# A change to a kernel

A Trainium2 kernel in Tile. Each change is traced through the code before it is run; then its result is given, and at the end why.

## The inputs

From the reference program:

~~~python
D_MODEL = 2048
BATCH = 1
SEQ = 256
DEPTH = 2
CTX_LEN = 256
GRID_W = 64
D_MIX = D_MODEL
HEAD_DIM = 128
ATTN_W = D_MIX // 2
N_HEADS = ATTN_W // HEAD_DIM
N_KV_HEADS = 2
GQA_GROUP = N_HEADS // N_KV_HEADS
KV_W = N_KV_HEADS * HEAD_DIM
POOL_W = D_MIX // 4
POOL_WINDOWS = (2, 4, 8, 16)
POOL_GROUPS = len(POOL_WINDOWS)
POOL_GC = POOL_W // POOL_GROUPS
FOURIER_W = D_MIX - ATTN_W - POOL_W
FOURIER_GROUPS = 4
FOURIER_GC = FOURIER_W // FOURIER_GROUPS
OFF_Q = 0
OFF_K = OFF_Q + ATTN_W
OFF_V = OFF_K + KV_W
OFF_POOL = OFF_V + KV_W
OFF_FOURIER = OFF_POOL + POOL_W
OFF_GATE = OFF_FOURIER + FOURIER_W
IN_W = OFF_GATE + D_MIX
Q_BLOCK = 128
ROPE_THETA = 10000.0
AXIS_ROT = HEAD_DIM // 2
EPS = 1e-6
DEPTH_2 = 1
D_MIX_2 = D_MODEL
GM_WIDTH = D_MIX_2 // 2
LRU_WIDTH = D_MIX_2 - GM_WIDTH
CHUNK = 128
GM_HEADS = 8
GM_HEAD_DIM = GM_WIDTH // GM_HEADS
LRU_HEADS = 8
LRU_BLOCK = LRU_WIDTH // LRU_HEADS
LRU_CONV = 4
LRU_C = 8.0
FFN_MULT = 3
D_FF = FFN_MULT * D_MODEL
def setup_inputs(seed=0):
    out = dict(first_inputs(seed))
    for name, value in second_inputs(seed + 1).items():
        if name != "x":
            out[name + "_2"] = value
    return out
def setup_inputs(seed=0):
    import zlib
    import numpy as np
    out = dict(_drawn_inputs(seed))
    spreads = {}
    factors = {'ctx': 3.182,
     'ada_b': 5.725,
     'norm_g': 8.0,
     'q_norm_g': 8.0,
     'k_norm_g': 8.0,
     'pool_scale': 8.0,
     'gm_v_g_2': 3.728,
     'gm_v_b_2': 21.489,
     'lru_ba_2': 24.499,
     'lru_bx_2': 8.0,
     'ffn_conv_b_2': 4.719}
    for name, (base, spread) in spreads.items():
        noise = np.random.default_rng([zlib.crc32(name.encode()), seed]).standard_normal(out[name].shape)
        drawn = base * np.exp(spread * noise) if base else spread * noise
        out[name] = __import__('jax').numpy.asarray(drawn.astype(out[name].dtype))
    for name, factor in factors.items():
        out[name] = (out[name] * factor).astype(out[name].dtype)
    return out
~~~

## The kernel

This version passes the check below. Parts that the changes do not touch are left out, as marked.

~~~python
from collections import deque
from contextlib import ExitStack, nullcontext
from functools import partial
import concourse.bass as bass
import concourse.tile as tile
from concourse import mybir
F32 = mybir.dt.float32
F32R = mybir.dt.float32r
AF = mybir.ActivationFunctionType
ALU = mybir.AluOpType
AX = mybir.AxisListType
PSUM = bass.MemoryType.PSUM
DRAM = bass.MemoryType.DRAM
P = 128
D = 2048
KT = D // P
NX = 256
NT = 512
IN_W = 4608
DFF = 6144
EPS = 1e-6
LN_EPS = 1e-5
WINDOWS = (2, 4, 8, 16)
def f(ap):
    return ap.bitcast(F32)
class Kern:
    def __init__(self, ctx, tc, a, out):
        self.tc, self.nc, self.a, self.out = tc, tc.nc, a, out
        self.pg = ctx.enter_context(tc.tile_pool(name="pg", bufs=1))
        self.ps = ctx.enter_context(tc.tile_pool(name="ps", bufs=1, space=PSUM))
        self.dr = ctx.enter_context(tc.tile_pool(name="dr", bufs=1, space=DRAM))
        self.q_slot = 0
        self.halves = {}
        self.queue, self.active = deque(), []
        self.slot, self.start_rate, self.start_acc, self.spent = 0, 0.5, 0.0, 0.0
        self.nacc = 0
        self.late = self.hot = False
    def A(self, name, dt=F32, shape=(P, 512)):
        return self.pg.tile(list(shape), dt, tag="A", bufs=48, name=name)
    def B(self, name, dt=F32, shape=(P, 512)):
        return self.pg.tile(list(shape), dt, tag="B", bufs=12, name=name)
    def C(self, name, dt=F32, shape=(P, 512)):
        return self.pg.tile(list(shape), dt, tag="C", bufs=8, name=name)
    def S(self, name, dt=F32, shape=(P, 512)):
        return self.pg.tile(list(shape), dt, tag="S", bufs=7, name=name)
    def half(self, name, i):
        if i % 2 == 0:
            self.halves[name] = self.C(name)
        return self.halves[name][:, (i % 2) * 256:(i % 2 + 1) * 256]
    def E(self, name, shape=(P, 512)):
        return self.pg.tile(list(shape), F32, tag="E", bufs=2, name=name)
    def one(self, name, shape, dt=F32, bufs=1):
        return self.pg.tile(list(shape), dt, tag=name, bufs=bufs, name=name)
    def small(self, name, shape):
        return self.pg.tile(list(shape), F32, tag="sm%d" % shape[-1], bufs=6 if shape[-1] < 64 else 2, name=name)
    BANKS = {"acc": 4, "misc": 3, "ada": 1}
    def bank(self, tag, name):
        return self.ps.tile([P, 512], F32, tag=tag, bufs=self.BANKS[tag], name=name)
    def accs(self, n, ring=None):
        if ring is None:
            ring = ["acc"] * 4 + (["ada"] if self.late else [])
        r = [self.bank(ring[(self.nacc + i) % len(ring)], "acc") for i in range(n)]
        self.nacc += n
        return r
    def misc(self, name="misc"):
        return self.bank("misc", name)
    def _issue(self, kind, src, nk, width):
        if kind == "page":
            raw = self.B("apage")
        else:
            raw = self.pg.tile([P, 1024], F32, tag="wraw", bufs=5, name="wraw")
        dst = raw[:, :width]
        if nk > 1:
            dst = dst.rearrange("p (k c) -> p k c", k=nk)
            src = src.rearrange("(k p) c -> p k c", p=P)
        self.nc.sync.dma_start(dst, src)
        return raw
    def _split(self, raw, width):
        hi = self.pg.tile([P, 1024], F32R, tag="whi", bufs=3, name="whi")
        lo = self.pg.tile([P, 1024], F32R, tag="wlo", bufs=3, name="wlo")
        with self.tc.high_priority() if self.hot else nullcontext():
            self.split(hi[:, :width], lo[:, :width], raw[:, :width])
        return hi, lo
    def execute(self, steps, ahead=3):
        plan = [r for st in steps for r in st[0]]
        ready = []
        p = nsplit = live = 0
        for reqs, fn in steps:
            n = len(reqs)
            if not n:
                fn()
                continue
            while len(ready) < min(len(plan), p + n + max(ahead, 2 * n)):
                ready.append(self._issue(*plan[len(ready)]))
            while nsplit < len(ready) and (plan[nsplit][0] != "w" or live < 3):
                if plan[nsplit][0] == "w":
                    ready[nsplit] = self._split(ready[nsplit], plan[nsplit][3])
# ... lines 98 to 104 left out
        self.flush()
    def defer(self, fn, *args):
        self.queue.append((fn, args))
    def rate(self, r):
        self.start_rate, self.start_acc = r, 0.0
    def _advance(self, item):
        try:
            item[0] = self.slot + next(item[1])
        except StopIteration:
            self.active.remove(item)
    def tick(self):
        self.slot += 1
        for item in list(self.active):
            if item[0] <= self.slot:
                self._advance(item)
        self.start_acc = min(self.start_acc + self.start_rate, 4.0)
        while self.start_acc >= 1.0 and self.queue and len(self.active) < 4:
            self.start_acc -= 1.0
            fn, args = self.queue.popleft()
            g = fn(*args)
            if g is not None:
# ... lines 126 to 128 left out
    def flush(self):
        self.until(lambda: not (self.queue or self.active))
    def until(self, cond):
        for _ in range(10000):
            if cond():
                return
            self.tick()
        raise RuntimeError("tasks that never end")
    def spend(self, us):
        self.spent += us
        while self.spent >= 1.25:
            self.spent -= 1.25
            self.tick()
    @staticmethod
    def mix_in(main, bg, first=0, per=1.0):
        out, bg, acc = [], list(bg), 0.0
        for i, st in enumerate(main):
            out.append(st)
            if i >= first:
                acc += per
                while acc >= 1.0 and bg:
                    out.append(bg.pop(0))
                    acc -= 1.0
        return out, bg
    def chunks(self, ncols, ks):
        kc = 1024 // ncols
        return [ks[i:i + kc] for i in range(0, len(ks), kc)]
    def req(self, w, c0, ncols, ch):
        return "w", w[ch[0] * P:(ch[-1] + 1) * P, c0:c0 + ncols], len(ch), len(ch) * ncols
    def mm3(self, out, lhi, llo, rhi, rlo, start, stop):
        mm = self.nc.tensor.matmul
        mm(out, lhi, rhi, start=start, stop=False)
        mm(out, lhi, rlo, start=False, stop=False)
        mm(out, llo, rhi, start=False, stop=stop)
    def proj_steps(self, w, c0, ncols, ks, body, merge):
        chs = self.chunks(ncols, ks)
        groups = [[ch] for ch in chs[:-merge]] + [chs[-merge:]]
        def step(i, chs, *ws):
            terms = [(k, kk * ncols, hi, lo) for ch, (hi, lo) in zip(chs, ws) for kk, k in enumerate(ch)]
            body(terms, i == 0, i == len(groups) - 1)
        return [([self.req(w, c0, ncols, ch) for ch in g], partial(step, i, g)) for i, g in enumerate(groups)]
    def proj_fm(self, w, c0, ncols, ks, hi, lo, n, evac, tags=None, merge=None):
        per = 512 // n
        nt = ncols // P
        banks = []
        def body(terms, first, last):
            if first:
                banks.extend(self.accs(nt // per, tags))
            for t in range(nt):
                b, i = divmod(t, per)
                dst = banks[b][:, i * n:(i + 1) * n]
                for x, (k, o, whi, wlo) in enumerate(terms):
                    cs = slice(o + t * P, o + (t + 1) * P)
                    self.mm3(dst, whi[:, cs], wlo[:, cs], hi(k), lo(k), first and x == 0 and i == 0,
                             last and x == len(terms) - 1 and i == per - 1)
                if last and i == per - 1:
                    evac(b, banks[b])
                self.spend(len(terms) * 3 * n / 2400.0)
        return self.proj_steps(w, c0, ncols, ks, body, merge or (2 if ncols == 1024 and tags is None else 1))
    def proj_tm(self, w, c0, ncols, ks, hi, lo, ntok, evac, tags=None, merge=None):
        nh = ncols // 512
        banks = []
        def body(terms, first, last):
            if first:
                banks.extend(self.accs(nh * ntok, tags))
            for h in range(nh):
                for t in range(ntok):
                    ps = banks[h * ntok + t]
                    for x, (k, o, whi, wlo) in enumerate(terms):
                        cs = slice(o + h * 512, o + (h + 1) * 512)
                        self.mm3(ps, hi(k)[:, t * P:(t + 1) * P], lo(k)[:, t * P:(t + 1) * P], whi[:, cs], wlo[:, cs],
                                 first and x == 0, last and x == len(terms) - 1)
                    if last:
                        evac(t, h, ps)
                    self.spend(len(terms) * 3 * 512 / 2400.0)
        return self.proj_steps(w, c0, ncols, ks, body, merge or (2 if ncols == 1024 and tags is None else 1))
    def split(self, hi, lo, src):
        self.nc.scalar.copy(hi, src)
        self.nc.vector.tensor_tensor(lo, src, f(hi), ALU.subtract)
    def ada_round(self, l, f0, n):
        w = self.a["ada_w"]
        kp = 512 // n
        kc = max(2, kp)
        st = {}
        def step(k0, *ws):
            nc = self.nc
            if k0 == 0:
                st["ps"] = self.bank("ada", "ada_ps")
            for kk in range(0, kc, 2):
                for j in range(4):
                    k = kk + j // 2
                    o = k % kp * n
                    nc.tensor.matmul(st["ps"][32 * j:32 * j + 32, :n], self.cstat[:, k0 + k, :],
                                     ws[k // kp * 2 + j % 2][:, o:o + n],
                                     start=k0 + kk == 0, stop=k0 + kk == KT - 2, tile_position=(0, 32 * j))
            if k0 + kc == KT:
                self.ada_sb = self.S("ada_sb")
                nc.scalar.copy(self.ada_sb[:, :n], st["ps"][:, :n])
        return [([("page", w[l, k * P:(k + kp) * P, c0:c0 + n], kp, 512)
                  for k in range(k0, k0 + kc, kp) for c0 in (f0, D + f0)], partial(step, k0)) for k0 in range(0, KT, kc)]
    def ada_finish(self, l, f0, n):
        nc = self.nc
        nb = n // P
        sb = self.ada_sb
        tp = self.misc("ada_t")
        for b in range(nb):
            nc.tensor.transpose(tp[:, b * P:(b + 1) * P], sb[:, b * P:(b + 1) * P], self.ident)
        tv = tp[:, :n].rearrange("p (b j m) -> p b j m", b=nb, m=32)
        ad = self.ad[l]
        t0 = f0 // P
        for i in range(2):
            s = slice(i * KT + t0, i * KT + t0 + nb)
            nc.vector.tensor_tensor(ad[:, s, :], tv[:, :, i, 0:2],
                                    self.adab[l][:, s].unsqueeze(2).to_broadcast([P, nb, 2]), ALU.add)
# ... lines 243 to 246 left out
    def ada_span(self, l, c0, nm):
        w = self.a["ada_w"]
        acc = []
        def step(k0, wt):
            nc = self.nc
            if k0 == 0:
                acc.append(self.E("acc0"))
                if nm == 2:
                    acc.append(self.bank("ada", "acc1"))
            for k in (k0, k0 + 1):
                x = wt[:, (k - k0) * 512:(k - k0 + 1) * 512]
                for m in range(nm):
                    cm = self.silu_c[:, m * 16 + k:m * 16 + k + 1]
                    if k == 0:
                        nc.vector.tensor_scalar(acc[m], x, cm, None, ALU.mult)
                    else:
                        nc.vector.scalar_tensor_tensor(acc[m], x, cm, acc[m], ALU.mult, ALU.add)
            if k0 == KT - 2:
                sums = []
                for m in range(nm):
                    sums.append(self.S("ada_acc"))
                    nc.scalar.copy(sums[m], acc[m])
                self.defer(self.ada_sum, l, c0, sums)
        return [([("raw", w[l, k * P:(k + 2) * P, c0:c0 + 512], 2, 1024)],
                 partial(step, k)) for k in range(0, KT, 2)]
    def ada_sum(self, l, c0, sums):
# ... lines 273 to 276 left out
        ps = self.misc("ada_ps")
# ... lines 278 to 288 left out
        t0 = c0 // P
        bias = self.adab[l][:, t0:t0 + 4].rearrange("p (j b) -> p b j", j=2)
        for m in range(nm):
            o = ad[:, t0:t0 + 4, m].rearrange("p (j b) -> p b j", j=2)
            nc.vector.tensor_tensor(o, tv[:, :, 2 * m:2 * m + 2, 0], bias, ALU.add)
        if 16 <= t0 < 32:
            ng = self.col("norm_g", l * 16 + t0 - 16, 4).unsqueeze(2).to_broadcast([P, 4, 2])
            nc.vector.scalar_tensor_tensor(self.gs[l][:, t0 - 16:t0 - 12, :], ad[:, t0:t0 + 4, :], 1.0, ng,
                                           ALU.add, ALU.mult)
    def col(self, name, i0=0, n=1):
        o = self.cmap[name] + i0
        return self.cols[:, o:o + n]
    def setup(self):
# ... lines 302 to 319 left out
        self.silu_c = th
        self.cstat = self.E("cstat", shape=(P, KT, 32))
        nc.vector.memset(self.cstat, 0.0)
        for m in range(2):
# ... lines 324 to 329 left out
    def columns(self, q, group):
        for _ in self.columns_later(q, group):
            pass
# ... lines 333 to 347 left out
    def dft_consts(self):
        nc, a = self.nc, self.a
        q = nc.gpsimd
        self.cn = self.C("cn", shape=(P, 2, 256))
        self.sn = self.C("sn", shape=(P, 2, 256))
        self.rcnt = self.one("rcnt", [P, 4, 16])
        self.ccsc = self.C("ccsc", shape=(P, 256))
        q.dma_start(self.ccsc, a["k_ccsc"])
        q.dma_start(self.rcnt, a["k_rcnt"].partition_broadcast(P))
        q.dma_start(self.cn, a["k_cn"].rearrange("(t p) m -> p t m", p=P))
        q.dma_start(self.sn, a["k_sn"].rearrange("(t p) m -> p t m", p=P))
    def setup_late(self):
# ... lines 360 to 370 left out
        for g in groups:
            self.defer(self.columns_later, q, g)
    def rope_consts(self, l):
        nc, a = self.nc, self.a
        q = nc.gpsimd
# ... lines 376 to 381 left out
        for n, sc in (("q", scale), ("k", 1.0)):
# ... lines 383 to 394 left out
            self.tab[n], self.gb[n] = t, g
    def mix_consts(self, l):
        nc, a = self.nc, self.a
        q = nc.gpsimd
# ... lines 399 to 415 left out
    def rstd_small(self, out, ss, n):
        nc = self.nc
        nc.vector.tensor_scalar(out, ss, 1.0 / n, EPS, ALU.mult, ALU.add)
        nc.gpsimd.tensor_tensor(out, out, self.nhalf[:, :out.shape[-1]], ALU.pow)
    def token_sums(self, sq, nt):
        s = self.misc("ssum")
        for t in range(nt):
            self.nc.tensor.matmul(s[:, t:t + 1], sq[:, t * P:(t + 1) * P], self.ones[:, 0:1], start=True, stop=True)
        return s[:, :nt]
    def rstd_col(self, sq, nt, n):
        s = self.token_sums(sq, nt)
        col = self.small("rs_col", (P, 4))[:, :nt]
        self.rstd_small(col, s, n)
        return col
    def rstd_tokens(self, sq, nt, n):
        return self.bcast_cols(self.rstd_col(sq, nt, n), nt)
    def bcast_cols(self, col, nt):
        nc = self.nc
        r = self.misc("rbc")
        for t in range(nt):
            b = self.small("bcw", (P, P))
            if t % 2:
                nc.scalar.activation(b, self.ident, AF.Copy, scale=col[:, t:t + 1])
            else:
                nc.vector.tensor_scalar(b, self.ident, col[:, t:t + 1], None, ALU.mult)
            nc.tensor.matmul(r[:, t * P:(t + 1) * P], self.ones, b, start=True, stop=True)
        return r
    def load_x(self):
        nc, a = self.nc, self.a
        xs = (a["x"][0], a["ctx"][0])
        ssp = self.one("ssp", [P, 4, 4])
        rs = self.one("rs0", [P, 4])
        xt = [[], [], [], []]
        for j in range(4):
            for t in range(4):
                x = self.A("xt")
                nc.sync.dma_start(x, xs[t // 2][(t % 2) * P:(t % 2 + 1) * P, j * 512:(j + 1) * 512])
                junk = self.S("junk")
                nc.scalar.activation(junk, x, AF.Square, accum_out=ssp[:, t, j:j + 1])
                xt[j].append(x)
        for k in range(KT):
            tp = self.misc("xT")
            for t in range(4):
                nc.tensor.transpose(tp[:, t * P:(t + 1) * P], xt[k // 4][t][:, k % 4 * P:(k % 4 + 1) * P], self.ident)
            self.xT.append(self.A("xT"))
            nc.vector.tensor_copy(self.xT[k], tp)
        ss = self.one("ss0", [P, 4])
        nc.vector.tensor_reduce(ss, ssp, axis=AX.X, op=ALU.add)
        self.rstd_small(rs, ss, D)
        rb = self.bcast_cols(rs, 4)
        self.rb0 = self.E("rb0")
        nc.scalar.copy(self.rb0, rb)
    def h_layer0(self, k):
        hi, lo = self.A("hhi", F32R), self.A("hlo", F32R)
        for m in range(2):
            s = slice(m * 256, (m + 1) * 256)
            self.modulate(0, k, m, self.rb0[:, s], hi[:, s], lo[:, s])
        self.h.append((hi, lo))
    def modulate(self, l, k, m, rb, hi, lo):
        nc = self.nc
        y = self.S("xn")
        sh = self.ad[l][:, k, m:m + 1]
        nc.vector.scalar_tensor_tensor(y[:, :256], self.xT[k][:, m * 256:(m + 1) * 256], self.gs[l][:, k, m:m + 1], rb,
                                       ALU.mult, ALU.mult)
        nc.scalar.activation(hi, y[:, :256], AF.Identity, bias=sh)
        nc.vector.scalar_tensor_tensor(lo, y[:, :256], sh, f(hi), ALU.add, ALU.subtract)
    def end_startup(self):
        self.hot = True
        self.in_order.__exit__(None, None, None)
    def spill_x(self, ks):
        if 0 in ks:
            self.xd = self.dr.tile([D, NT], F32, name="xd")
        dep = mybir.DependencyInfo(mybir.DependencyClass.Sync, mybir.DependencyReason.DATA)
        for k in ks:
            ins = self.nc.sync.dma_start(self.xd[k * P:(k + 1) * P, :], self.xT[k])
            self.tc.add_manual_dep(getattr(ins, "ins", ins), self.fin, dep, reason="after the startup's loads")
    def Q(self, name):
        return self.A(name) if self.l == 0 else self.B(name)
    def qk_post(self, n, t, y, nh):
        nc = self.nc
        w = nh * P
        z = self.S("qz")
        yv = y[:, :w].rearrange("p (h d) -> p h d", h=nh)
        zv = z[:, :w].rearrange("p (h d) -> p h d", h=nh)
        nc.scalar.activation(z[:, :w], y[:, :w], AF.Square)
        ss = self.small("qss", (P, 4))[:, :nh]
        nc.vector.tensor_reduce(ss, zv, axis=AX.X, op=ALU.add)
        rs = self.small("qrs", (P, 4))[:, :nh]
        self.rstd_small(rs, ss, P)
        nc.vector.tensor_tensor(yv, yv, rs.unsqueeze(2).to_broadcast([P, nh, P]), ALU.mult)
        if t >= 2:
            nc.gpsimd.tensor_tensor(yv, yv, self.gb[n].unsqueeze(1).to_broadcast([P, nh, P]), ALU.mult)
            return
        tab = self.tab[n]
        z5 = z[:, :w].rearrange("p (h x s i) -> p h x s i", h=nh, x=2, s=2)
        y5 = y[:, :w].rearrange("p (h x s i) -> p h x s i", h=nh, x=2, s=2)
        sv = tab[:, 1, t].rearrange("p (x s i) -> p x s i", x=2, s=2)
        for s in range(2):
            nc.vector.tensor_tensor(z5[:, :, :, s, :], y5[:, :, :, 1 - s, :],
                                    sv[:, :, s, :].unsqueeze(1).to_broadcast([P, nh, 2, 32]), ALU.mult)
        nc.vector.tensor_tensor(yv, yv, tab[:, 0, t].unsqueeze(1).to_broadcast([P, nh, P]), ALU.mult)
        nc.vector.tensor_tensor(y[:, :w], y[:, :w], z[:, :w], ALU.add)
    def evac_kv(self, t, ps):
        nc = self.nc
        y = self.Q("kq")
        nc.scalar.copy(y[:, 0:256], ps[:, 0:256])
        nc.scalar.copy(self.v[t // 2][:, t % 2, :], ps[:, 256:512])
        self.defer(self.k_tail, t, y)
    def k_tail(self, t, y):
        nc = self.nc
        self.qk_post("k", t, y, 2)
        yield 10
        tp = self.misc("kTp")
        for h in range(2):
            nc.tensor.transpose(tp[:, h * P:(h + 1) * P], y[:, h * P:(h + 1) * P], self.ident)
        for h in range(2):
            nc.scalar.copy(self.kT[h][:, t * P:(t + 1) * P], tp[:, h * P:(h + 1) * P])
        self.nk += 1
        self.q_slot = self.slot
    def evac_q(self, g, t, ps):
        y = self.Q("qq")
        self.nc.scalar.copy(y, ps)
        self.defer(self.q_tail, g, t, y)
    def q_tail(self, g, t, y):
        nc = self.nc
        self.qk_post("q", t, y, 4)
        yield 10
        tp = self.misc("qTp")
        for h in range(4):
            nc.tensor.transpose(tp[:, h * P:(h + 1) * P], y[:, h * P:(h + 1) * P], self.ident)
        qT = self.B("qT")
        nc.scalar.copy(qT, tp)
        self.qT[g, t] = qT
    def attention(self, g, t, h):
        nc = self.nc
        while (g, t) not in self.qT or self.nk < 4 or self.slot < self.q_slot + 2:
            yield 1
        k0, nk = (0, 512) if t < 2 else (256, 256)
        sc = self.misc("sc")
        nc.tensor.matmul(sc[:, :nk], self.qT[g, t][:, h * P:(h + 1) * P], self.kT[g][:, k0:k0 + nk], start=True, stop=True)
        mx = self.small("mx", (P, 1))
        nc.vector.tensor_reduce(mx, sc[:, :nk], axis=AX.X, op=ALU.max, negate=True)
# ... lines 558 to 560 left out
        rc = self.small("rc", (P, 1))
        nc.vector.reciprocal(rc, sm)
        nc.vector.tensor_scalar(p[:, :nk], p[:, :nk], rc, None, ALU.mult)
        yield 3
        tp = self.misc("pTp")
        for c in range(nk // P):
            nc.tensor.transpose(tp[:, c * P:(c + 1) * P], p[:, c * P:(c + 1) * P], self.ident)
        pT = self.S("pT")
        nc.scalar.copy(pT[:, :nk], tp[:, :nk])
        yield 2
        o = self.misc("pv")
        for c in range(nk // P):
            nc.tensor.matmul(o[:, :P], self.v[(k0 // P + c) // 2][:, c % 2, g * P:(g + 1) * P], pT[:, c * P:(c + 1) * P],
                             start=c == 0, stop=c == nk // P - 1)
        nc.vector.tensor_copy(self.mixed(g * 4 + h)[:, t * P:(t + 1) * P], o[:, :P])
    def pool_branch(self, gi, src, n):
        nc = self.nc
        us = []
        for s in range(n // 256):
            u = self.Q("pu")
            nc.gpsimd.memset(u[:, 0:8], 0.0)
            nc.gpsimd.memset(u[:, 264:272], 0.0)
            nc.scalar.copy(u[:, 8:264], src[:, s * 256:(s + 1) * 256])
            us.append(u)
        self.defer(self.pool_tail, gi, us, n)
    def pool_tail(self, gi, us, n):
        nc = self.nc
        win = WINDOWS[gi]
        res = self.S("pooled")
        for s, u in enumerate(us):
            cur, half = u, 1
            lo, hi = 0, 272
            while half < win:
                nw = self.S("pw_")
                a, b = (1, 0) if half == 1 else (half // 2, half // 2)
                lo, hi = lo + a, hi - b
                nc.gpsimd.tensor_tensor(nw[:, lo:hi], cur[:, lo - a:hi - a], cur[:, lo + b:hi + b], ALU.add)
                cur = nw
                half *= 2
            r = res[:, s * 256:(s + 1) * 256]
            nc.vector.scalar_tensor_tensor(r, cur[:, 8:264], 1.0 / win, u[:, 8:264], ALU.mult, ALU.subtract)
            for e, t in ((0, 0), (8, 248)):
                nc.vector.tensor_tensor(r[:, t:t + 8], cur[:, 8 + t:16 + t], self.rcnt[:, gi, e:e + 8], ALU.mult)
                nc.vector.tensor_tensor(r[:, t:t + 8], r[:, t:t + 8], u[:, 8 + t:16 + t], ALU.subtract)
        yield 10
        y = self.misc("poolmm")
        nc.tensor.matmul(y[:, :n], self.pw[:, gi, :], res[:, :n], start=True, stop=True)
        nc.scalar.activation(self.mixed(8 + gi)[:, :n], y[:, :n], AF.Copy, scale=self.col("pool_scale", self.l * 4 + gi))
    def fourier_branch(self, gi, src, n):
        u = self.mixed(12 + gi)
        self.nc.scalar.copy(u[:, :n], src)
        self.defer(self.fourier_tail, gi, u, n)
    def fourier_tail(self, gi, u, n):
        nc = self.nc
        yield 2
        for i in range(n // 256):
            zp = self.misc("fz")
            for t in range(2):
                nc.tensor.matmul(zp[:, t * 256:(t + 1) * 256], u[:, (i * 2 + t) * P:(i * 2 + t + 1) * P],
                                 self.ab[gi // 2][:, gi % 2, :], start=True, stop=True)
            z = self.S("fzs", shape=(P, 2, 256))
            nc.vector.tensor_copy(z.rearrange("p a b -> p (a b)"), zp)
            yield 3
            y = self.misc("fy")
            for t in range(2):
                nc.tensor.matmul(y[:, :256], z[:, t, 0:P], self.cn[:, t, :], start=t == 0, stop=False)
                nc.tensor.matmul(y[:, :256], z[:, t, P:2 * P], self.sn[:, t, :], start=False, stop=t == 1)
            nc.scalar.copy(self.mixed(12 + gi)[:, i * 256:(i + 1) * 256], y[:, :256])
    def gate(self, j, src, n):
        nc = self.nc
        t = self.S("th")
        nc.scalar.activation(t[:, :n], src, AF.Tanh, scale=0.5)
        nc.vector.scalar_tensor_tensor(t[:, :n], t[:, :n], 1.0, src, ALU.add, ALU.mult)
        m = self.mixed(j)[:, :n]
        nc.vector.scalar_tensor_tensor(m, t[:, :n], 0.5, m, ALU.mult, ALU.mult)
    def layer0(self):
        nc, a = self.nc, self.a
        w_in, w_out = a["w_in"][0], a["w_out"][0]
        self.nh = 0
        self.h, self.mix, self.qT, self.pr = [], [None] * KT, {}, {}
        def mixed(j):
            if self.mix[j] is None:
                self.mix[j] = self.A("mix")
            return self.mix[j]
        self.mixed = mixed
        hi = lambda k: self.h[k][0]
        lo = lambda k: self.h[k][1]
        ks = list(range(KT))
        fm = lambda c0, n, evac, **kw: self.proj_fm(w_in, c0, n, ks, hi, lo, NT, evac, **kw)
        pool = lambda b: (lambda t, ps: self.pool_branch(b + t, ps, NT))
        kvc, pc = self.chunks(512, ks), self.chunks(256, ks)
        kv = self.proj_tm(w_in, 1024, 512, ks, hi, lo, 4, lambda t, h, ps: self.evac_kv(t, ps))
        p01 = fm(1536, 256, pool(0), tags=["misc", "misc"])
        steps = []
        side, done = [], 0
        for size in [256] * 7 + [128] * 2:
            m, left = self.mix_in(self.ada_round(0, done * P, size), side[:-1], per=0.8)
            steps += m + left + side[-1:] + [([], partial(self.ada_finish, 0, done * P, size))]
            if done == 4:
                steps.append(([], partial(self.rope_consts, 0)))
            new = done + size // P
            steps += [([], partial(self.h_layer0, k)) for k in range(done, new)]
            side = [st for st, ch in list(zip(p01, pc)) + list(zip(kv, kvc)) if done <= ch[-1] < new]
            done = new
            if done == 12:
                steps.append(([], self.kv_alloc))
        ada = []
        for l, first, last in ((0, 4096, 6144), (1, 0, 4096)):
            for c0 in range(first, last, 512):
                ada += self.ada_span(l, c0, 2)
        for c0 in range(4096, 5120, 512):
            ada += self.ada_span(1, c0, 1)
        later = lambda fn, *args: ([], partial(self.defer, fn, *args))
        flush = [([], self.flush)]
        main = [([], partial(self.spill_x, range(16))), ([], self.end_startup), later(self.mix_consts, 0)] + side
        for g in range(2):
            main += self.proj_tm(w_in, g * 512, 512, ks, hi, lo, 4, lambda t, h, ps, g=g: self.evac_q(g, t, ps))
            main += [later(self.attention, g, t, h) for t in range(4) for h in range(4)]
        main.append(([], self.setup_late))
        main += fm(2048, 512, lambda t, ps: self.fourier_branch(t, ps, NT))
        main += fm(2048 - 256, 256, pool(2))
        order = list(range(8, 16)) + list(range(8))
        def prod(j):
            ph, pl = self.A("phi", F32R), self.A("plo", F32R)
            self.split(ph, pl, self.mix[j])
            self.pr[j] = (ph, pl)
        prods = [([], partial(prod, j)) for j in order]
        for g in (2, 3, 0, 1):
            if g == 0:
                main += flush
            gate = fm(2560 + g * 512, 512, lambda t, ps, g=g: self.gate(g * 4 + t, ps, NT))
            if g == 1:
                gate, _ = self.mix_in(gate, prods[:12], per=2.0)
            main += gate
        main += prods[12:]
        def reload(g):
            for k in range(g * 4, g * 4 + 4):
                self.xT[k] = self.A("xT")
                nc.gpsimd.dma_start(self.xT[k], self.xd[k * P:(k + 1) * P, :])
        def resid(k, ps, ms):
            xT = self.xT[k]
            for i, m in enumerate(ms):
                s = slice(m * 256, (m + 1) * 256)
                nc.vector.scalar_tensor_tensor(xT[:, s], ps[:, i * 256:(i + 1) * 256], self.ad[0][:, 32 + k, m:m + 1],
                                               xT[:, s], ALU.mult, ALU.add)
            if k == 0:
                self.sqa = self.E("sqa")
            s = slice(ms[0] * 256, (ms[-1] + 1) * 256)
            self.sum_sq(self.sqa[:, s], xT[:, s], k == 0)
        def evac(g, b, ps):
            resid(g * 4 + b, ps, (0, 1))
        def evac_half(m, b, ps):
            for j in range(2):
                resid(12 + b * 2 + j, ps[:, j * 256:(j + 1) * 256], (m,))
        for g in range(3):
            main.append(([], partial(reload, g)))
            main += self.proj_fm(w_out, g * 512, 512, order, lambda k: self.pr[k][0], lambda k: self.pr[k][1], NT,
                                 partial(evac, g))
            if g == 1:
                main += [([], partial(self.rope_consts, 1)), later(self.mix_consts, 1)]
        main.append(([], partial(reload, 3)))
        for m in (1, 0):
            s = slice(m * 256, (m + 1) * 256)
            main += self.proj_fm(w_out, 1536, 512, order, lambda k, s=s: self.pr[k][0][:, s],
                                 lambda k, s=s: self.pr[k][1][:, s], NX, partial(evac_half, m))
            main.append(later(self.h_layer1, m))
        n_proj = sum(1 for st in main if st[0]) - 12
        out, acc, done = [], 0.0, 0
        for st in main:
            out.append(st)
            if st[0]:
                acc += len(ada) / n_proj
                while done < len(ada) and done < acc:
                    out.append(ada[done])
                    done += 1
        return steps + out + ada[done:]
    def kv_alloc(self):
        self.kT = [self.B("kT") for _ in range(2)]
        self.v = [self.B("v", shape=(P, 2, 256)) for _ in range(2)]
        self.nk = 0
    def sum_sq(self, acc, x, first):
        nc = self.nc
        if first:
            nc.scalar.activation(acc, x, AF.Square)
            return
        n = x.shape[-1]
        sq = self.S("sqt")
        nc.scalar.activation(sq[:, :n], x, AF.Square)
        nc.gpsimd.tensor_tensor(acc, acc, sq[:, :n], ALU.add)
    def h_layer1(self, m):
        nc = self.nc
        s = slice(m * 256, (m + 1) * 256)
        yield 3
        col = self.rstd_col(self.sqa[:, s], 2, D)
        yield 2
        rb = self.bcast_cols(col, 2)
        for k in range(KT):
            self.modulate(1, k, m, rb[:, :256], self.pr[k][0][:, s], self.pr[k][1][:, s])
            if k % 2:
                yield 1
        self.nh += 1
    def begin_layer1(self):
        self.l = 1
        self.late = True
        self.qT = {}
        self.kv_alloc()
        self.mixed = lambda j: self.xT[j][:, 256:512]
        self.h = self.pr
    def layer1(self):
        nc, a = self.nc, self.a
        w_in, w_out = a["w_in"][1], a["w_out"][1]
        ks = list(range(KT))
        hi = lambda k: self.h[k][0][:, 0:256]
        lo = lambda k: self.h[k][1][:, 0:256]
        later = lambda fn, *args: ([], partial(self.defer, fn, *args))
        steps = [([], self.begin_layer1)]
        for m in (1, 0):
            sl = slice(m * 256, (m + 1) * 256)
            steps.append(([], lambda m=m: self.until(lambda: self.nh >= 2 - m)))
            steps += self.proj_tm(w_in, 1024, 512, ks, lambda k, s=sl: self.h[k][0][:, s], lambda k, s=sl: self.h[k][1][:, s],
                                  2, lambda t, h, ps, m=m: self.evac_kv(m * 2 + t, ps))
        main = []
        for g in range(2):
            main += self.proj_tm(w_in, g * 512, 512, ks, hi, lo, 2, lambda t, h, ps, g=g: self.evac_q(g, t, ps))
            main += [later(self.attention, g, t, h) for t in range(2) for h in range(4)]
        def evac_pf(b, ps):
            for j in range(2):
                i = b * 2 + j
                if i < 4:
                    self.pool_branch(i, ps[:, j * 256:(j + 1) * 256], NX)
                else:
                    self.fourier_branch(i - 4, ps[:, j * 256:(j + 1) * 256], NX)
        def evac_g(g, b, ps):
            for j in range(2):
                i = g * 8 + b * 2 + j
                self.gate(i, ps[:, j * 256:(j + 1) * 256], NX)
                self.split(self.h[i][0][:, 256:512], self.h[i][1][:, 256:512], self.mixed(i))
        main += self.proj_fm(w_in, 1536, 1024, ks, hi, lo, NX, evac_pf)
        for g in (1, 0):
            if g == 0:
                main.append(([], self.flush))
            main += self.proj_fm(w_in, 2560 + g * 1024, 1024, ks, hi, lo, NX, partial(evac_g, g))
        ada = []
        for c0 in range(5120, 6144, 512):
            ada += self.ada_span(1, c0, 1)
        main, ada = self.mix_in(main, ada, first=20, per=0.6)
        steps += main + ada
        order = list(range(8, 16)) + list(range(8))
        def evac(g, b, ps):
            for j in range(2):
                k = g * 8 + b * 2 + j
                x = self.xT[k][:, 0:256]
                nc.vector.scalar_tensor_tensor(x, ps[:, j * 256:(j + 1) * 256], self.ad[1][:, 32 + k, 0:1], x,
                                               ALU.mult, ALU.add)
                self.after_layer1(k)
        def begin_out():
            sq = self.E("sq1")
            self.sqx, self.sqy = sq[:, 0:256], sq[:, 256:512]
        steps += [([], begin_out), later(self.block2_consts)]
        for g in range(2):
            steps += self.proj_fm(w_out, g * 1024, 1024, order, lambda k: self.h[k][0][:, 256:512],
                                  lambda k: self.h[k][1][:, 256:512], NX, partial(evac, g))
        return steps
    def after_layer1(self, k):
        nc = self.nc
        x = self.xT[k][:, 0:256]
        fg = self.col("final_norm_g", k)
        nc.vector.tensor_scalar(self.xT[k][:, 256:512], x, fg, None, ALU.mult)
        self.sum_sq(self.sqx, x, k == 0)
        self.sum_sq(self.sqy, self.xT[k][:, 256:512], k == 0)
        h = self.S("h2")
        nc.vector.tensor_scalar(h[:, :256], self.xT[k][:, 256:512], self.col("norm1_g", k), None, ALU.mult)
        hi, lo = self.h[k]
        self.split(hi[:, 0:256], lo[:, 0:256], h[:, :256])
# ... lines 835 to 858 left out
    def block2_consts(self):
# ... lines 860 to 862 left out
        T = lambda n: self.one("spl_" + n, [P, 8])
# ... lines 864 to 912 left out
    def block2(self):
        nc, a = self.nc, self.a
        w_in, w_out = a["w_in_2"][0], a["w_out_2"][0]
        ks = list(range(KT))
        hi = lambda k: self.h[k][0][:, 0:256]
        lo = lambda k: self.h[k][1][:, 0:256]
        self.xr, self.yl, self.ym = [None] * 8, [None] * 8, [None] * 8
        self.vt, self.yh, self.h3 = {}, {}, []
        later = lambda fn, *args: ([], partial(self.defer, fn, *args))
        def begin():
            sqp = self.E("sqp")
            self.sqm, self.sql = sqp[:, 0:256], sqp[:, 256:512]
        steps = [([], self.flush), later(self.block2_rstd), later(begin), ([], partial(self.rate, 0.8))]
# ... lines 926 to 934 left out
        def begin_out():
            self.sq2 = self.E("sq2")[:, 0:256]
            self.x2d = self.dr.tile([NX, D], F32, name="x2d")
        steps.append(([], begin_out))
        def evac(g, b, ps):
            for j in range(2):
                self.resid2(g * 8 + b * 2 + j, ps[:, j * 256:(j + 1) * 256])
# ... lines 942 to 944 left out
        def end():
            yield 8
            rb = self.rstd_tokens(self.sq2, 2, D)
            self.r3b = self.E("r3b", shape=(P, 256))
            nc.vector.tensor_copy(self.r3b, rb[:, :256])
        steps.append(later(end))
        return steps
    def scaled(self, name, ps, r):
        x = self.S(name)
        self.nc.vector.tensor_tensor(x.rearrange("p (j t) -> p j t", j=2), ps.rearrange("p (j t) -> p j t", j=2),
                                     r.unsqueeze(1).to_broadcast([P, 2, 256]), ALU.mult)
        return x
    def lru_front(self, b, ps):
        x = self.scaled("xl", ps, self.r12b)
        for j in range(2):
            self.defer(self.lru_conv, b * 2 + j, x[:, j * 256:(j + 1) * 256])
    def lru_conv(self, i, x):
        nc = self.nc
        y = self.half("xr", i)
        cw = lambda w: self.col("lru_conv_w", w * 8 + i)
        nc.scalar.activation(y, x, AF.Identity, scale=cw(3), bias=self.col("lru_conv_b", i))
        for d in (1, 2, 3):
            nc.vector.scalar_tensor_tensor(y[:, d:], x[:, :256 - d], cw(3 - d), y[:, d:], ALU.mult, ALU.add)
        self.xr[i] = y
# ... lines 969 to 990 left out
    def lru_scan(self, i):
        nc = self.nc
        th, a, b = self.xT[i][:, 0:256], self.xT[8 + i][:, 0:256], self.xr[i]
        nc.scalar.activation(th, th, AF.Sqrt, scale=-1.0)
        nc.gpsimd.tensor_tensor(b, b, th, ALU.mult)
        nc.vector.tensor_tensor_scan(th, a, b, 0.0, ALU.mult, ALU.add)
    def lru_out(self, b, ps):
        g = self.scaled("gl", ps, self.r12b)
        self.nc.scalar.activation(g, g, AF.Gelu_apprx_tanh)
        for j in range(2):
            self.defer(self.lru_gate, b * 2 + j, g[:, j * 256:(j + 1) * 256])
    def lru_gate(self, i, g):
        nc = self.nc
        y = self.xT[i][:, 0:256]
        nc.vector.tensor_tensor(y, y, g, ALU.mult)
        self.yl[i] = y
        self.sum_sq(self.sql, y, i == 0)
    def evac_v(self, t, h, ps):
        nc = self.nc
        v = self.C("vt")
        nc.scalar.activation(v, ps, AF.Gelu_apprx_tanh, scale=self.r12[:, t:t + 1])
        self.vt[t, h] = v
    def layernorm_v(self, t):
        nc = self.nc
        st = self.small("bst", (P, 12))
# ... lines 1016 to 1027 left out
    def gm_out(self, b, ps):
        u = self.scaled("gu", ps, self.r12b)
        self.nc.scalar.activation(u, u, AF.Gelu_apprx_tanh)
        for j in range(2):
            self.gm_mix(b * 2 + j, u[:, j * 256:(j + 1) * 256])
# ... lines 1033 to 1068 left out
        hi, lo = t3[:, 0:256], t3[:, 256:512]
# ... lines 1070 to 1073 left out
    def spill_x2(self, j):
        nc = self.nc
        yield 3
        for t in range(2):
            tp = self.misc("x2t")
            for b in range(4):
                nc.tensor.transpose(tp[:, b * P:(b + 1) * P], self.xT[j * 4 + b][:, t * P:(t + 1) * P], self.ident)
            s = self.S("x2s")
            nc.scalar.copy(s, tp)
            nc.gpsimd.dma_start(self.x2d[t * P:(t + 1) * P, j * 512:(j + 1) * 512], s)
    def ffn_conv(self, i, ps):
        nc = self.nc
        xy = self.S("fxy")
        x, y = xy[:, 0:256], xy[:, 256:512]
        nc.vector.tensor_tensor(x, ps, self.r3b, ALU.mult)
        cw = lambda w: self.col("ffn_conv_w%d" % w, i)
        nc.scalar.activation(y, x, AF.Identity, scale=cw(2), bias=self.col("ffn_conv_b", i))
        for d in (1, 2):
            nc.vector.scalar_tensor_tensor(y[:, d:], x[:, :256 - d], cw(2 - d), y[:, d:], ALU.mult, ALU.add)
        return y
# ... lines 1094 to 1096 left out
        ks = list(range(KT))
        hi = lambda k: self.h3[k][0]
        lo = lambda k: self.h3[k][1]
# ... lines 1100 to 1102 left out
        def gate_tail(g, i, ps):
            y = self.ffn_conv(g * 8 + i, ps)
            ge[i] = self.half("ge", i)
            nc.scalar.activation(ge[i], y, AF.Gelu_apprx_tanh)
        def val_tail(g, i, ps):
            y = self.ffn_conv(48 + g * 8 + i, ps)
            nc.vector.tensor_tensor(y, y, ge[i], ALU.mult)
            t = self.A("act", F32R)
            self.split(t[:, 0:256], t[:, 256:512], y)
            act[g * 8 + i] = (t[:, 0:256], t[:, 256:512])
        def evac_gate(g, b, ps):
            for j in range(2):
                self.defer(gate_tail, g, b * 2 + j, ps[:, j * 256:(j + 1) * 256])
        def evac_val(g, b, ps):
            for j in range(2):
                self.defer(val_tail, g, b * 2 + j, ps[:, j * 256:(j + 1) * 256])
        steps = [([], partial(self.rate, 0.3))]
# ... lines 1120 to 1123 left out
        def begin_down():
            self.ssf = self.one("ssf", [P, 2, 4])
            for j in range(4):
                t = self.C("fg")
                nc.scalar.dma_start(t, a["final_g_2"][j * 512:(j + 1) * 512].partition_broadcast(P))
                fg.append(t)
            for t in range(2):
                for j in range(4):
                    r = self.B("x2r")
                    nc.gpsimd.dma_start(r, self.x2d[t * P:(t + 1) * P, j * 512:(j + 1) * 512])
                    res[t, j] = r
        steps.append(([], begin_down))
        def evac(j0, t, h, ps):
            j = j0 + h
            r = res[t, j]
            nc.vector.tensor_tensor(r, ps, r, ALU.add)
            junk = self.S("junk2")
            nc.scalar.activation(junk, r, AF.Square, accum_out=self.ssf[:, t, j:j + 1])
            (nc.vector if j == 3 else nc.gpsimd).tensor_tensor(r, r, fg[j], ALU.mult)
# ... lines 1143 to 1161 left out
    def run(self):
        self.l = 0
        self.xT = []
        E = mybir.EngineType
        self.in_order = self.tc.manual_schedule(engines={E.DVE, E.Pool})
        self.in_order.__enter__()
        self.setup()
        self.load_x()
        self.execute(self.layer0() + self.layer1() + self.block2() + self.ffn())
def build(tc, a, out):
    with ExitStack() as ctx:
        Kern(ctx, tc, a, out).run()
# ... lines 1174 to 1192 left out
        lo = np.clip(t - w // 2, 0, NX - 1)
        hi = np.clip(t + (w - w // 2) - 1, 0, NX - 1)
# ... lines 1195 to 1197 left out
_INS = ["x", "c", "ctx", "c_ctx", "ada_w", "ada_b", "norm_g", "w_in", "q_norm_g", "k_norm_g", "pool_w", "pool_scale",
# ... lines 1199 to 1202 left out
def kernel(**inputs):
# ... lines 1204 to 1210 left out
    for n, v in given.items():
        arrays[f"in_{n}_dram"] = v
        aps[n] = nc.dram_tensor(f"in_{n}_dram", v.shape, mybir.dt.from_np(v.dtype), kind="ExternalInput").ap()
    out = nc.dram_tensor("out_0_dram", (1, NX, D), F32, kind="ExternalOutput").ap()
# ... lines 1215 to 1219 left out
~~~

## The check

Each version is built for the chip and then run in the instruction-level simulator with its race detector on. The run must end, and the outputs must be finite and agree with the reference within bounds. A version can fail by a data race, a semaphore race, a deadlock, NaN or inf, wrong values, a read of memory that it has not written, or a refusal by the build. The simulator fills memory that was never written with NaN and refuses most reads of bytes that still belong to an earlier tile. Tile gives a tile its slot at its first write; tiles of one tag take their slots in the order in which the code first writes them, while other ready work may be reordered; a deadlock over slots is found when the kernel is built.

## Change 1, to the kernel above

~~~diff
--- before.py
+++ after.py
@@ -42,7 +42,7 @@
     def C(self, name, dt=F32, shape=(P, 512)):
         return self.pg.tile(list(shape), dt, tag="C", bufs=8, name=name)
     def S(self, name, dt=F32, shape=(P, 512)):
-        return self.pg.tile(list(shape), dt, tag="S", bufs=7, name=name)
+        return self.pg.tile(list(shape), dt, tag="S", bufs=9, name=name)
     def half(self, name, i):
         if i % 2 == 0:
             self.halves[name] = self.C(name)
@@ -68,7 +68,7 @@
         if kind == "page":
             raw = self.B("apage")
         else:
-            raw = self.pg.tile([P, 1024], F32, tag="wraw", bufs=5, name="wraw")
+            raw = self.pg.tile([P, 1024], F32, tag="wraw", bufs=4, name="wraw")
         dst = raw[:, :width]
         if nk > 1:
             dst = dst.rearrange("p (k c) -> p k c", k=nk)
@@ -457,7 +457,7 @@
             tp = self.misc("xT")
             for t in range(4):
                 nc.tensor.transpose(tp[:, t * P:(t + 1) * P], xt[k // 4][t][:, k % 4 * P:(k % 4 + 1) * P], self.ident)
-            self.xT.append(self.A("xT"))
+            self.xT.append(self.A("xT") if k < 14 else self.C("xT"))
             nc.vector.tensor_copy(self.xT[k], tp)
         ss = self.one("ss0", [P, 4])
         nc.vector.tensor_reduce(ss, ssp, axis=AX.X, op=ALU.add)
@@ -515,6 +515,30 @@
                                     sv[:, :, s, :].unsqueeze(1).to_broadcast([P, nh, 2, 32]), ALU.mult)
         nc.vector.tensor_tensor(yv, yv, tab[:, 0, t].unsqueeze(1).to_broadcast([P, nh, P]), ALU.mult)
         nc.vector.tensor_tensor(y[:, :w], y[:, :w], z[:, :w], ALU.add)
+    def part_page(self, name, key, i, ps):
+        if i == 0:
+            self.parts[name, key] = self.mixed(12 + key) if name == "f" else self.Q(name)
+            self.nc.scalar.copy(self.parts[name, key], ps)
+        else:
+            y = self.parts[name, key]
+            self.nc.vector.tensor_tensor(y, ps, y, ALU.add)
+        return self.parts[name, key]
+    def part_kv(self, i, t, ps):
+        if i < 3:
+            self.part_page("kq", t, i, ps)
+            return
+        y = self.parts["kq", t]
+        self.nc.vector.tensor_tensor(y[:, 0:256], ps[:, 0:256], y[:, 0:256], ALU.add)
+        self.nc.vector.tensor_tensor(self.v[t // 2][:, t % 2, :], ps[:, 256:512], y[:, 256:512], ALU.add)
+        self.defer(self.k_tail, t, y)
+    def part_q(self, i, g, t, ps):
+        y = self.part_page("qq", (g, t), i, ps)
+        if i == 3:
+            self.defer(self.q_tail, g, t, y)
+    def part_fourier(self, i, gi, ps):
+        u = self.part_page("f", gi, i, ps)
+        if i == 3:
+            self.queue.appendleft((self.fourier_tail, (gi, u, NT)))
     def evac_kv(self, t, ps):
         nc = self.nc
         y = self.Q("kq")
@@ -582,7 +606,7 @@
             nc.gpsimd.memset(u[:, 264:272], 0.0)
             nc.scalar.copy(u[:, 8:264], src[:, s * 256:(s + 1) * 256])
             us.append(u)
-        self.defer(self.pool_tail, gi, us, n)
+        self.queue.appendleft((self.pool_tail, (gi, us, n)))
     def pool_tail(self, gi, us, n):
         nc = self.nc
         win = WINDOWS[gi]
@@ -606,6 +630,7 @@
         y = self.misc("poolmm")
         nc.tensor.matmul(y[:, :n], self.pw[:, gi, :], res[:, :n], start=True, stop=True)
         nc.scalar.activation(self.mixed(8 + gi)[:, :n], y[:, :n], AF.Copy, scale=self.col("pool_scale", self.l * 4 + gi))
+        self.npf += 1
     def fourier_branch(self, gi, src, n):
         u = self.mixed(12 + gi)
         self.nc.scalar.copy(u[:, :n], src)
@@ -626,6 +651,7 @@
                 nc.tensor.matmul(y[:, :256], z[:, t, 0:P], self.cn[:, t, :], start=t == 0, stop=False)
                 nc.tensor.matmul(y[:, :256], z[:, t, P:2 * P], self.sn[:, t, :], start=False, stop=t == 1)
             nc.scalar.copy(self.mixed(12 + gi)[:, i * 256:(i + 1) * 256], y[:, :256])
+        self.npf += 1
     def gate(self, j, src, n):
         nc = self.nc
         t = self.S("th")
@@ -636,8 +662,8 @@
     def layer0(self):
         nc, a = self.nc, self.a
         w_in, w_out = a["w_in"][0], a["w_out"][0]
-        self.nh = 0
-        self.h, self.mix, self.qT, self.pr = [], [None] * KT, {}, {}
+        self.nh = self.npf = 0
+        self.h, self.mix, self.qT, self.pr, self.parts = [], [None] * KT, {}, {}, {}
         def mixed(j):
             if self.mix[j] is None:
                 self.mix[j] = self.A("mix")
@@ -648,22 +674,29 @@
         ks = list(range(KT))
         fm = lambda c0, n, evac, **kw: self.proj_fm(w_in, c0, n, ks, hi, lo, NT, evac, **kw)
         pool = lambda b: (lambda t, ps: self.pool_branch(b + t, ps, NT))
-        kvc, pc = self.chunks(512, ks), self.chunks(256, ks)
-        kv = self.proj_tm(w_in, 1024, 512, ks, hi, lo, 4, lambda t, h, ps: self.evac_kv(t, ps))
         p01 = fm(1536, 256, pool(0), tags=["misc", "misc"])
-        steps = []
-        side, done = [], 0
-        for size in [256] * 7 + [128] * 2:
-            m, left = self.mix_in(self.ada_round(0, done * P, size), side[:-1], per=0.8)
-            steps += m + left + side[-1:] + [([], partial(self.ada_finish, 0, done * P, size))]
-            if done == 4:
-                steps.append(([], partial(self.rope_consts, 0)))
-            new = done + size // P
-            steps += [([], partial(self.h_layer0, k)) for k in range(done, new)]
-            side = [st for st, ch in list(zip(p01, pc)) + list(zip(kv, kvc)) if done <= ch[-1] < new]
-            done = new
-            if done == 12:
-                steps.append(([], self.kv_alloc))
+        def ada_chunk(f0, n, extra=()):
+            t0, nb = f0 // P, n // P
+            return (self.ada_round(0, f0, n) + [([], partial(self.ada_finish, 0, f0, n))]
+                    + [([], partial(self.h_layer0, k)) for k in range(t0, t0 + nb)] + list(extra))
+        def part(i):
+            ks = list(range(4 * i, 4 * i + 4))
+            st = self.proj_tm(w_in, 1024, 512, ks, hi, lo, 4, lambda t, h, ps: self.part_kv(i, t, ps))
+            for g in range(2):
+                st += self.proj_tm(w_in, g * 512, 512, ks, hi, lo, 4, lambda t, h, ps, g=g: self.part_q(i, g, t, ps))
+            return st + self.proj_fm(w_in, 2048, 512, ks, hi, lo, NT, partial(self.part_fourier, i)) + [p01[i]]
+        parts = [part(i) for i in range(4)]
+        steps = ada_chunk(0, 256)
+        m, left = self.mix_in(ada_chunk(256, 256), parts[0][:1], first=4, per=1.0)
+        steps += m + left + [([], partial(self.rope_consts, 0))]
+        bg = [ada_chunk(512, 256) + ada_chunk(768, 256),
+              [([], partial(self.spill_x, range(8)))] + ada_chunk(1024, 256) + ada_chunk(1280, 256),
+              [([], partial(self.spill_x, range(8, 12)))] + ada_chunk(1536, 256) + ada_chunk(1792, 128)
+              + ada_chunk(1920, 128)]
+        for i in range(3):
+            m, left = self.mix_in(parts[i][1 if i == 0 else 0:], bg[i], per=len(bg[i]) / (8.0 if i == 0 else 9.0))
+            steps += m + left
+        steps += [([], self.kv_alloc), ([], partial(self.spill_x, range(12, 16))), ([], self.end_startup)]
         ada = []
         for l, first, last in ((0, 4096, 6144), (1, 0, 4096)):
             for c0 in range(first, last, 512):
@@ -672,12 +705,9 @@
             ada += self.ada_span(1, c0, 1)
         later = lambda fn, *args: ([], partial(self.defer, fn, *args))
         flush = [([], self.flush)]
-        main = [([], partial(self.spill_x, range(16))), ([], self.end_startup), later(self.mix_consts, 0)] + side
-        for g in range(2):
-            main += self.proj_tm(w_in, g * 512, 512, ks, hi, lo, 4, lambda t, h, ps, g=g: self.evac_q(g, t, ps))
-            main += [later(self.attention, g, t, h) for t in range(4) for h in range(4)]
+        main = [later(self.mix_consts, 0)] + parts[3]
+        main += [later(self.attention, g, t, h) for g in range(2) for t in range(4) for h in range(4)]
         main.append(([], self.setup_late))
-        main += fm(2048, 512, lambda t, ps: self.fourier_branch(t, ps, NT))
         main += fm(2048 - 256, 256, pool(2))
         order = list(range(8, 16)) + list(range(8))
         def prod(j):
@@ -688,6 +718,8 @@
         for g in (2, 3, 0, 1):
             if g == 0:
                 main += flush
+            elif g == 2:
+                main.append(([], lambda: self.until(lambda: self.npf == 8)))
             gate = fm(2560 + g * 512, 512, lambda t, ps, g=g: self.gate(g * 4 + t, ps, NT))
             if g == 1:
                 gate, _ = self.mix_in(gate, prods[:12], per=2.0)
~~~

### Trace

1. Diff in order.
- Tag `S` goes from 7 to 9 slots of 2048 B. Tag `wraw` goes from 5 to 4 slots of 4096 B.
- `xT[14]` and `xT[15]` move from tag `A` (48) to tag `C` (8).
- New `part_page`, `part_kv`, `part_q` and `part_fourier` keep partial sums in SBUF.
- `pool_tail` is queued at the front. `npf` counts finished pool and Fourier tails.
- Layer 0 now runs K in four quarters. `spill_x` runs in ranges 0-7, 8-11 and 12-15. `kv_alloc` moves later.
- All 32 attentions follow `parts[3]`. An `until(npf == 8)` precedes gate group 2.

2. Space: S gains 2 × 2048 = 4096 B and wraw loses 4096 B, so the net is 0. The page-tag totals do not grow.

3. Are the quarters indexed correctly? `part(i)` uses k = 4i..4i+3. `chunks(512, ks)` gives two chunks of two k, so kv, q0, q1 and Fourier take 2 steps each. `p01[i]` adds one, making 9, and `p01` has exactly four groups of four k. `first` is true at each part's i == 0, so each part restarts its banks with `start`. `p01` starts only in part 0 and stops in part 3. Each sum is closed by its own flags.

4. Does `self.h[k]` exist when used? `ada_chunk(0,256)` makes h0,1, and `parts[0][:1]` reads k 0,1 only. h2,3 exist before `parts[0][1:]`. `bg[0]` gives 4-7 before part 1, `bg[1]` gives 8-11 before part 2, and `bg[2]` gives 12-15 before part 3. The appended `left` lists guarantee this. The sizes 256 × 7 + 128 × 2 cover 2048.

5. Values of the partials: at i = 0, `scalar.copy(self.parts[name, key], ps)` writes all 512 columns. Parts 1 and 2 add. At i = 3, `part_kv` adds halves into y and `v`, and `k_tail` reads only y[:, 0:256]. Each add has one PSUM input and one SBUF input with an SBUF output in fp32, which is legal for VectorE. `proj_fm` at n = 512 calls evac(b, bank), which matches `part_fourier(i, gi, ps)`. `self.v` is created by `kv_alloc` before part 3.

6. PSUM: `p01` holds two of the three misc banks from part 0 to its evacuation. `ada_finish` and the k tails rotate through the third. Each part needs 4 acc banks and evacuates them at once. In this kernel's one PSUM pool, the different tags share no bank.

7. Tag A in startup, counting xT 14, partials 4 + 8 + 4 = 16, and h 2 per k.
- After h7: 14 + 16 + 16 = 46.
- Spill 0-7 gives 38, and h8-11 brings 46. Spill 8-11 gives 42.
- h12-14 add 6, giving 48. h15 needs two more while `xT[12]` and `xT[13]` still hold slots.
Is this a deadlock? Their remaining readers are the spill DMAs on SP. Those need `self.fin`; modulate 12 and 13, which read the same tiles, are done earlier. Only DVE and Pool are held in order, so an SP spill that is ready can go before the blocked h15 write. The line setting `self.fin` is left out. If it names an ada finish or an earlier load, nothing in the printed spill depends on h15. No cycle follows from the printed lines.

8. Spill contents: `if 0 in ks` creates `xd` once, in range(8). Each range follows the modulates that read those xT. All 16 ranges of rows are written before `reload` reads them. This closes on the tile dependencies of `xd`.

9. After startup A is full: 32 h + 16 partials. `p01[3]` writes four `pu`. Could `pool_tail`, pushed to the front, take misc ahead of the k tails that free the `kq` slots? That would be a cycle. Each t of a kv, q or Fourier step spends 1.28 us, about one tick. Counted from part 3's start, kv evacuates at ticks 4-8. `start_acc` is capped at 4 and full by then, so the k tails start around 5-12 and resume 10 later, by about 22. The pool evacuations fall at about 32 and 34. All four `kq` are already read in the code by then, and the four `pu` fit.

10. `mixed(8)` and `mixed(9)` need slots next. `pool_tail` finishes its reads of `us` before `yield 10`, so its own `pu` slots are free by the copy into `mixed(8+gi)`. At pools 2 and 3 (about tick 52) a worst count is 32 + 4 + 4 `qq` + 8 `pu` = 48, or 46 with mix 8 and 9 in place of the older `pu`. The final set is 32 + 16 = 48.

11. Tag B: 8 `qT` plus kT 2 and v 2 make 12, exactly the slots, since attention now follows every q tail in the queue. The ada pages are done by then. `rope_consts` and `mix_consts` are partly left out, so another B user cannot be judged.

12. Tag C: xT 14 and 15 hold 2 of 8 until the last spill; cn, sn and ccsc take 3. The tags of the tables in `rope_consts` are left out. `mix_consts` is queued after spill 12-15.

13. `ada_sum` now waits behind 32 attentions, and each pending span holds two S tiles. n_proj is 9 + 4 + 32 + 24 + 16 - 12 = 73, so 112 / 73 = 1.53 ada steps per projection step. Span 1 ends at step 6, ahead of the attentions in the queue. `flush` comes after step 9 + 4 + 16 = 29, where 44 ada steps have run, which is 5 spans. At most spans 2-5 are pending: 8 tiles, within 9 slots. The remaining slot circulates, since `pT` is taken after the transposes that read p, and those need only misc. This is tight but open.

14. Does `until(npf == 8)` end? Four pool tails and four Fourier tails each add one. They sit at the queue's front, and no attention blocks for ever, because q and k tails precede it. Gate group 2 therefore finds mix 8-11 written.

15. Does Fourier run before its constants? `rcnt` comes from `dft_consts` together with `cn` and `sn`, and the earlier code's pool tails needed `rcnt` before `setup_late`, so the call is early. `ab` is made in left-out lines. If it belongs to `mix_consts`, that is queued first, about 28 ticks before the first Fourier tail.

16. The four wraw slots: with n = 1, `execute` keeps about four requests ready and up to three of them split. A fifth load only waits for an earlier split or for an ada span's reads of its `raw` tile, and no split needs a later load.

17. Weighing: no certain fault was found. The riskiest new access is the write of h15 into a full tag A, closed by `self.nc.sync.dma_start(self.xd[...], self.xT[k])` being free to run first on SP. Next comes the S pressure, closed by `main += flush`. The residual risk is a slot deadlock through tags B or C in unseen lines. The forecast is that the version passes.

Verdict before the run: it passes the check (chance of passing: 71 in 100).

### Result

The version passed the check. It also gave the right result on a Trainium2 chip.

## Why change 1 passed

A near version deadlocked:

~~~text
DeadlockException: Deadlock detected!
Tile pT_3872 (needed by I-3873, InstTensorCopy from kernel.py::593) is waiting for a slot of tag 'S' of pool 'pg' (bufs=7); all of that tag's slots are held by ada_acc_2817, ada_acc_2819, ada_acc_3328, ada_acc_3330, ada_acc_3832, ada_acc_3834, p_3820.
Tile acc1_4343 (needed by I-4345, InstTensorScalarPtr from kernel.py::261) is waiting for a slot of tag 'ada' of pool 'ps' (bufs=1); all of that tag's slots are held by acc1_3843.
[cut]
~~~

From that version to this one:

~~~diff
--- before.py
+++ after.py
@@ -43,5 +43,5 @@
         return self.pg.tile(list(shape), dt, tag="C", bufs=8, name=name)
     def S(self, name, dt=F32, shape=(P, 512)):
-        return self.pg.tile(list(shape), dt, tag="S", bufs=7, name=name)
+        return self.pg.tile(list(shape), dt, tag="S", bufs=9, name=name)
     def half(self, name, i):
         if i % 2 == 0:
@@ -69,5 +69,5 @@
             raw = self.B("apage")
         else:
-            raw = self.pg.tile([P, 1024], F32, tag="wraw", bufs=5, name="wraw")
+            raw = self.pg.tile([P, 1024], F32, tag="wraw", bufs=4, name="wraw")
         dst = raw[:, :width]
         if nk > 1:
@@ -539,5 +539,5 @@
         u = self.part_page("f", gi, i, ps)
         if i == 3:
-            self.defer(self.fourier_tail, gi, u, NT)
+            self.queue.appendleft((self.fourier_tail, (gi, u, NT)))
     def evac_kv(self, t, ps):
         nc = self.nc
@@ -631,4 +631,5 @@
         nc.tensor.matmul(y[:, :n], self.pw[:, gi, :], res[:, :n], start=True, stop=True)
         nc.scalar.activation(self.mixed(8 + gi)[:, :n], y[:, :n], AF.Copy, scale=self.col("pool_scale", self.l * 4 + gi))
+        self.npf += 1
     def fourier_branch(self, gi, src, n):
         u = self.mixed(12 + gi)
@@ -651,4 +652,5 @@
                 nc.tensor.matmul(y[:, :256], z[:, t, P:2 * P], self.sn[:, t, :], start=False, stop=t == 1)
             nc.scalar.copy(self.mixed(12 + gi)[:, i * 256:(i + 1) * 256], y[:, :256])
+        self.npf += 1
     def gate(self, j, src, n):
         nc = self.nc
@@ -661,5 +663,5 @@
         nc, a = self.nc, self.a
         w_in, w_out = a["w_in"][0], a["w_out"][0]
-        self.nh = 0
+        self.nh = self.npf = 0
         self.h, self.mix, self.qT, self.pr, self.parts = [], [None] * KT, {}, {}, {}
         def mixed(j):
@@ -717,4 +719,6 @@
             if g == 0:
                 main += flush
+            elif g == 2:
+                main.append(([], lambda: self.until(lambda: self.npf == 8)))
             gate = fm(2560 + g * 512, 512, lambda t, ps, g=g: self.gate(g * 4 + t, ps, NT))
             if g == 1:
~~~

The weak place is tag `S` while the spans' `ada_sum` calls wait in the queue behind 32 attentions. Each finished span with `nm == 2` keeps two `ada_acc` tiles until its `ada_sum` runs.

In the near version `S` had 7 slots. The message shows six held by three spans' `ada_acc` pairs and the seventh by `p_3820`. `pT_3872` finds none, and the next span's `acc1_4343` waits behind `acc1_3843` for the one `ada` bank. So one slot left beside the sums was not enough for `p` and `pT`. That the slots of tag `S` are held comes from the message; that a tile gets its slot at its first write comes from the stated slot rule.

With `bufs=9` the same holders leave two slots free. `wraw` at `bufs=4` pays for it: 2 × 2048 B against 4096 B.

The other lines likely ease the pressure. `self.until(lambda: self.npf == 8)` ticks the queue before gate group 2 with no span step between. `appendleft` puts the Fourier tails in front, so they start sooner; the wait would reach eight with `defer` too, since every tail in the queue is run in the end. The wait also fixes that gates 8 to 15 follow their tails in the code.

Which of these parts alone would be enough is not run. No program came from the near version, so that deadlock never reaches a chip.

The trace in hindsight. Step 13 found the tag at risk but closed it wrongly. "The remaining slot circulates" is false: with six sums in seven slots one slot remained, `p_3820` held it, and `pT_3872` never got one. So step 17's "closed by `main += flush`" is not a closure: step 13's bound of 8 sums in 9 slots leaves that same single slot.

Two counts in step 13 are false. "Span 1 ends at step 6": 5 × 112/73 = 7.67 already draws the eighth ada step, so step 5. "44 ada steps": 29 × 112/73 = 44.49 draws 45; still five spans.

Steps 7, 11, 12 and 15 leaned on the left-out `self.fin`, `rope_consts` and `mix_consts`. The pass settles that tags A, B and C do not deadlock.

When a deferred task that frees tiles is queued behind many others using the same tag, count the tiles held at each point and check that the slots left let the tasks ahead finish; here one spare slot for `p` and `pT` deadlocked.
